# Seven-product (Winograd) form for one column block of the normed SwiGLU up-projections

A Trainium2 kernel in Tile, reviewed for correctness before it was run.

## The reference

~~~python
import math
import jax, jax.numpy as jnp
from jax import lax
import numpy as np
D_MODEL = 1024
BATCH = 1
SEQ = 256
DEPTH = 2
CHUNK = 128
N_SGU_GROUPS = 8
SGU_WIDTH = D_MODEL
SGU_GROUP = SGU_WIDTH // N_SGU_GROUPS
DIFF_HEAD_DIM = 64
N_DIFF_HEADS = D_MODEL // (2 * DIFF_HEAD_DIM)
DIFF_QK_WIDTH = N_DIFF_HEADS * 2 * DIFF_HEAD_DIM
DIFF_V_WIDTH = N_DIFF_HEADS * 2 * DIFF_HEAD_DIM
Q_BLOCK = 128
ROPE_THETA = 10000.0
N_BRANCH = 2
IN_WIDTH = 2 * SGU_WIDTH + 2 * DIFF_QK_WIDTH + DIFF_V_WIDTH + N_BRANCH * D_MODEL
SPLITS = [SGU_WIDTH, 2 * SGU_WIDTH, 2 * SGU_WIDTH + DIFF_QK_WIDTH,
          2 * SGU_WIDTH + 2 * DIFF_QK_WIDTH,
          2 * SGU_WIDTH + 2 * DIFF_QK_WIDTH + DIFF_V_WIDTH]
D_FF = 2816
ALPHA = (2.0 * DEPTH) ** 0.25
BETA = (8.0 * DEPTH) ** -0.25
LN_EPS = 1e-5
kernel_name = "hybrid_sgu_diffattn_macaron_deepnorm"
def _lambda_init(layer):
    return 0.8 - 0.6 * math.exp(-0.3 * layer)
def _layernorm(x, g, b):
    xf = x.astype(jnp.float32)
    mu = jnp.mean(xf, axis=-1, keepdims=True)
    var = jnp.mean(jnp.square(xf - mu), axis=-1, keepdims=True)
    y = (xf - mu) * lax.rsqrt(var + LN_EPS)
    return (y * g.astype(jnp.float32) + b.astype(jnp.float32)).astype(x.dtype)
def _rmsnorm(x, g):
    xf = x.astype(jnp.float32)
    y = xf * lax.rsqrt(jnp.mean(jnp.square(xf), axis=-1, keepdims=True) + LN_EPS)
    return (y * g.astype(jnp.float32)).astype(x.dtype)
def _swiglu(x, w1, w3, w2):
    return (jax.nn.silu(x @ w1) * (x @ w3)) @ w2
def _rope(x, cos, sin):
    c = cos[None, :, None, None, :]
    s = sin[None, :, None, None, :]
    xf = x.astype(jnp.float32)
    x1, x2 = jnp.split(xf, 2, axis=-1)
    out = jnp.concatenate([x1 * c - x2 * s, x2 * c + x1 * s], axis=-1)
    return out.astype(x.dtype)
def _chunked_sgu(u, v, g, b, w_s, b_s):
    bsz, seq, _ = v.shape
    v = _layernorm(v, g, b)
    n_chunks = seq // CHUNK
    vb = v.reshape(bsz, n_chunks, CHUNK, N_SGU_GROUPS, SGU_GROUP)
    causal = jnp.tril(jnp.ones((CHUNK, CHUNK), dtype=bool))
    w = jnp.where(causal[None], w_s, jnp.zeros((), w_s.dtype))
    s = jnp.einsum('gtr,bnrgc->bntgc', w, vb) + b_s.T[None, None, :, :, None]
    return u * s.reshape(bsz, seq, SGU_WIDTH).astype(u.dtype)
def _diff_attention(q, k, v, lam):
    bsz, seq = q.shape[:2]
    n_blocks = seq // Q_BLOCK
    qb = q.reshape(bsz, n_blocks, Q_BLOCK, N_DIFF_HEADS, 2, DIFF_HEAD_DIM).swapaxes(0, 1)
    k_pos = jnp.arange(seq)
    scale = DIFF_HEAD_DIM ** -0.5
    neg = jnp.finfo(jnp.float32).min
    def one_block(args):
        q_blk, i = args
        s = jnp.einsum('bqhmd,bkhmd->bhmqk', q_blk, k).astype(jnp.float32) * scale
        q_pos = i * Q_BLOCK + jnp.arange(Q_BLOCK)
        mask = k_pos[None, :] <= q_pos[:, None]
        s = jnp.where(mask, s, neg)
        p = jax.nn.softmax(s, axis=-1)
        a = p[:, :, 0] - lam * p[:, :, 1]
        return jnp.einsum('bhqk,bkhe->bqhe', a.astype(v.dtype), v)
    out = lax.map(one_block, (qb, jnp.arange(n_blocks)))
    return out.swapaxes(0, 1).reshape(bsz, seq, N_DIFF_HEADS, 2 * DIFF_HEAD_DIM)
def _mixer(x, layer, w_in, gate_b, sgu_ln_g, sgu_ln_b, sgu_w, sgu_b, lam, diff_ln_g,
           w_branch, w_out, cos, sin):
    bsz, seq, _ = x.shape
    z = x @ w_in
    u, v, q, k, val, gates = jnp.split(z, SPLITS, axis=-1)
    u = jax.nn.gelu(u, approximate=False)
    v = jax.nn.gelu(v, approximate=False)
    h_a = _chunked_sgu(u, v, sgu_ln_g, sgu_ln_b, sgu_w, sgu_b)
    q = _rope(q.reshape(bsz, seq, N_DIFF_HEADS, 2, DIFF_HEAD_DIM), cos, sin)
    k = _rope(k.reshape(bsz, seq, N_DIFF_HEADS, 2, DIFF_HEAD_DIM), cos, sin)
    val = val.reshape(bsz, seq, N_DIFF_HEADS, 2 * DIFF_HEAD_DIM)
    lam_init = _lambda_init(layer)
    lf = lam.astype(jnp.float32)
    lam_full = (jnp.exp(jnp.sum(lf[0] * lf[1])) - jnp.exp(jnp.sum(lf[2] * lf[3]))
                + lam_init)
    o = _diff_attention(q, k, val, lam_full)
    o = _rmsnorm(o, diff_ln_g) * (1.0 - lam_init)
    h_b = o.reshape(bsz, seq, DIFF_V_WIDTH)
    g = jax.nn.sigmoid(gates.reshape(bsz, seq, N_BRANCH, D_MODEL) + gate_b)
    m = g[:, :, 0] * (h_a @ w_branch[0]) + g[:, :, 1] * (h_b @ w_branch[1])
    return m @ w_out
def setup_inputs(seed: int = 0) -> dict:
    key = jax.random.key(seed)
    ks = jax.random.split(key, 20)
    f32 = jnp.float32
    nrm = lambda k, shape, s: jax.random.normal(k, shape, f32) * s
    x = jax.random.normal(ks[0], (BATCH, SEQ, D_MODEL), f32)
    w_in = nrm(ks[1], (DEPTH, D_MODEL, IN_WIDTH), D_MODEL ** -0.5)
    gate_b = nrm(ks[2], (DEPTH, N_BRANCH, D_MODEL), 0.02)
    sgu_ln_g = 1.0 + nrm(ks[3], (DEPTH, SGU_WIDTH), 0.02)
    sgu_ln_b = nrm(ks[4], (DEPTH, SGU_WIDTH), 0.02)
    sgu_w = nrm(ks[5], (DEPTH, N_SGU_GROUPS, CHUNK, CHUNK), CHUNK ** -0.5)
    sgu_b = 1.0 + nrm(ks[6], (DEPTH, N_SGU_GROUPS, CHUNK), 0.02)
    lam = nrm(ks[7], (DEPTH, 4, DIFF_HEAD_DIM), 0.1)
    diff_ln_g = 1.0 + nrm(ks[8], (DEPTH, 2 * DIFF_HEAD_DIM), 0.02)
    w_branch = jnp.concatenate([
        nrm(ks[9], (DEPTH, 1, SGU_WIDTH, D_MODEL), BETA * SGU_WIDTH ** -0.5),
        nrm(ks[10], (DEPTH, 1, DIFF_V_WIDTH, D_MODEL), BETA * DIFF_V_WIDTH ** -0.5)], axis=1)
    w_out = nrm(ks[11], (DEPTH, D_MODEL, D_MODEL), BETA * D_MODEL ** -0.5)
    ffn_w1 = nrm(ks[12], (DEPTH, 2, D_MODEL, D_FF), D_MODEL ** -0.5)
    ffn_w3 = nrm(ks[13], (DEPTH, 2, D_MODEL, D_FF), D_MODEL ** -0.5)
    ffn_w2 = nrm(ks[14], (DEPTH, 2, D_FF, D_MODEL), BETA * D_FF ** -0.5)
    ln_g = 1.0 + nrm(ks[15], (DEPTH, 3, D_MODEL), 0.02)
    ln_b = nrm(ks[16], (DEPTH, 3, D_MODEL), 0.02)
    return {"x": x, "w_in": w_in, "gate_b": gate_b, "sgu_ln_g": sgu_ln_g,
            "sgu_ln_b": sgu_ln_b, "sgu_w": sgu_w, "sgu_b": sgu_b, "lam": lam,
            "diff_ln_g": diff_ln_g, "w_branch": w_branch, "w_out": w_out,
            "ffn_w1": ffn_w1, "ffn_w3": ffn_w3, "ffn_w2": ffn_w2,
            "ln_g": ln_g, "ln_b": ln_b}
def reference(x, w_in, gate_b, sgu_ln_g, sgu_ln_b, sgu_w, sgu_b, lam, diff_ln_g,
              w_branch, w_out, ffn_w1, ffn_w3, ffn_w2, ln_g, ln_b):
    seq = x.shape[1]
    pos = jnp.arange(seq, dtype=jnp.float32)
    inv_freq = ROPE_THETA ** (-jnp.arange(0, DIFF_HEAD_DIM, 2, dtype=jnp.float32) / DIFF_HEAD_DIM)
    ang = pos[:, None] * inv_freq[None, :]
    cos, sin = jnp.cos(ang), jnp.sin(ang)
    for l in range(DEPTH):
        h = _swiglu(x, ffn_w1[l, 0], ffn_w3[l, 0], ffn_w2[l, 0])
        x = _layernorm(ALPHA * x + 0.5 * h, ln_g[l, 0], ln_b[l, 0])
        h = _mixer(x, l, w_in[l], gate_b[l], sgu_ln_g[l], sgu_ln_b[l], sgu_w[l], sgu_b[l],
                   lam[l], diff_ln_g[l], w_branch[l], w_out[l], cos, sin)
        x = _layernorm(ALPHA * x + h, ln_g[l, 1], ln_b[l, 1])
        h = _swiglu(x, ffn_w1[l, 1], ffn_w3[l, 1], ffn_w2[l, 1])
        x = _layernorm(ALPHA * x + 0.5 * h, ln_g[l, 2], ln_b[l, 2])
    return x
_drawn_inputs = setup_inputs
def setup_inputs(seed=0):
    import zlib
    import numpy as np
    out = dict(_drawn_inputs(seed))
    spreads = {}
    factors = {'gate_b': 8.0,
     'sgu_ln_g': 161.768,
     'sgu_ln_b': 161.522,
     'sgu_b': 96.049,
     'lam': 3.78,
     'diff_ln_g': 33.259}
    for name, (base, spread) in spreads.items():
        noise = np.random.default_rng([zlib.crc32(name.encode()), seed]).standard_normal(out[name].shape)
        drawn = base * np.exp(spread * noise) if base else spread * noise
        out[name] = __import__('jax').numpy.asarray(drawn.astype(out[name].dtype))
    for name, factor in factors.items():
        out[name] = (out[name] * factor).astype(out[name].dtype)
    return out
~~~

## The kernel before

This version passed the check below.

Parts that the change does not touch are left out, as marked.

~~~python
import math
from contextlib import ExitStack, contextmanager, nullcontext
import numpy as np
import concourse.bass as bass
import concourse.tile as tile
from concourse import mybir
from concourse._compat import with_exitstack
from concourse.masks import make_causal_mask, make_identity
F32 = mybir.dt.float32
F32R = mybir.dt.float32r
BF16 = mybir.dt.bfloat16
I32 = mybir.dt.int32
U16 = mybir.dt.uint16
AF = mybir.ActivationFunctionType
ALU = mybir.AluOpType
AX = mybir.AxisListType
P = 128
D = 1024
T = 256
NT = T // P
KT = D // P
DEPTH = 2
DFF = 2816
FT = DFF // P
NB = 5
FB = 4 * NB
FA = FB - 4
HEADS = 8
HD = 64
GROUPS = 8
ALPHA = (2.0 * DEPTH) ** 0.25
EPS = 1e-5
CH = 2048
HC = CH // 2
NEG = -1e30
TAIL = 8
ROPE_THETA = 10000.0
STEP = 1000
WARM = 37
BIG = 3e38
RAW, HL = 4, 8
RSQRT_START = -554050368.0
# ... lines 43 to 45 left out
def trunk(ctx, tc, x, xT, w13a, w13b, w2, wb, wqk, wu, wg, wgr, wbr, wbrr, wo, gateb, gatebr, sgug, sgub, sguwT, sgubias, lam, diffg,
          lng, lnb, lngT, lnbT, cosT, sinT, out):
    nc = tc.nc
    V, A, G, PE = nc.vector, nc.scalar, nc.gpsimd, nc.tensor
    ctx.enter_context(tc.manual_schedule(engines={mybir.EngineType.PE}))
    const = ctx.enter_context(tc.tile_pool(name="const", bufs=1))
    raw_pool = ctx.enter_context(tc.tile_pool(name="raw", bufs=RAW))
    hi_pool = ctx.enter_context(tc.tile_pool(name="hi", bufs=HL))
    lo_pool = ctx.enter_context(tc.tile_pool(name="lo", bufs=HL))
    xs = ctx.enter_context(tc.tile_pool(name="xs", bufs=2))
    act = ctx.enter_context(tc.tile_pool(name="act", bufs=26))
    res = ctx.enter_context(tc.tile_pool(name="res", bufs=2))
    tmp = ctx.enter_context(tc.tile_pool(name="tmp", bufs=2))
    small = ctx.enter_context(tc.tile_pool(name="small", bufs=3))
    psum = ctx.enter_context(tc.tile_pool(name="psum", bufs=4, space=bass.MemoryType.PSUM))
# ... lines 61 to 64 left out
    def bank():
        return psum.tile([P, 512], F32, tag="main", name=name("bank"))
    def side_bank():
        return psum.tile([P, 512], F32, tag="side", name=name("sbank"))
    def slots(s, n, dtype=F32):
        return [act.tile([P, 512], dtype, tag="slot", name=name(s)) for _ in range((n + 1) // 2)]
    def view(tiles, per=2):
        return lambda k: tiles[k // per][:, (k % per) * T : (k % per + 1) * T]
    def both(k):
        return x_cat[k // 4][:, k % 4]
    def parts(f):
        return (lambda k: f(k)[:, :T]), (lambda k: f(k)[:, T:])
    def t512(s, n=3):
        return tmp.tile([P, 512], F32, tag="main", name=name(s), bufs=n)
    def s512(s, n=4):
        return tmp.tile([P, 512], F32, tag="side", name=name(s), bufs=n)
    def sm(s, n, dtype=F32, bufs=2):
        return small.tile([P, n], dtype, tag=f"{s}{n}", name=name(s), bufs=bufs)
# ... lines 83 to 94 left out
    tasks = []
    def beat(w):
        clock[0] += w
        for task in list(tasks):
            if task[0] <= clock[0]:
                turn(task)
    def turn(task):
        try:
            task[0] = clock[0] + next(task[1])
        except StopIteration:
            tasks.remove(task)
    def beside(task, delay):
        tasks.append([clock[0] + delay, task])
    def finish_tasks():
        while tasks:
            for task in list(tasks):
                turn(task)
    gate, behind_norm, sooner = [], [None], []
    latest, added, emptied, silu, turned_by, loaded, spread = [None, None], [None], [None], [None], [None], [None], [None]
    def behind(ins):
        return tc.issue_after(ins) if ins is not None else nullcontext()
    def stream(src, width=CH, sub=HC, lent=(), after=(None, None), pool=()):
        step()
        raw = raw_pool.tile([P, CH], F32, tag="raw", name=name("raw"))
        for g in gate:
            g[0] -= 1
        while len(gate) > 1 and gate[1][0] < 0:
            gate.pop(0)
        with behind(gate[0][1] if gate and gate[0][0] < 0 else None):
            loaded[0] = nc.sync.dma_start(raw[:, :width], src).ins
        out = []
        first = sooner.pop() if sooner else latest
        for o in range(0, width, HC):
            eng = G if o // HC in pool else V
            if o // HC in lent:
                hi, lo = ([act.tile([P, 512], F32R, tag="slot", name=name(n)) for _ in range(2)] for n in ("lhi", "llo"))
                at = [(hi[j], lo[j]) for j in range(2)]
            else:
                hi = hi_pool.tile([P, HC], F32R, tag="hi", name=name("whi"))
                lo = lo_pool.tile([P, HC], F32R, tag="lo", name=name("wlo"))
                at = [(hi[:, p : p + sub], lo[:, p : p + sub]) for p in range(0, HC, sub)]
            for p, (h, w) in zip(range(0, HC, sub), at):
                r = raw[:, o + p : o + p + sub]
                with behind(first[0]):
                    A.activation(h, r, AF.Copy)
                with behind(after[o // HC] or (first[1] if eng is V else None)):
                    eng.tensor_tensor(out=w, in0=r, in1=h.bitcast(F32), op=ALU.subtract)
            out.append((hi, lo))
        return out
    def planes(v):
        return v.bitcast(U16).rearrange("p (w c) -> p w c", w=2)
    def numbers(v):
        return v.bitcast(U16).rearrange("p (c w) -> p w c", w=2)
    def parted(src, out):
        for w in range(2):
            G.tensor_copy(out=planes(out)[:, w], in_=numbers(src)[:, w])
    def moved(src, out):
        return nc.sync.dma_start(out.bitcast(U16).rearrange("p (k t) -> p k t", t=P), src.bitcast(U16),
                                 transpose=True).ins
    def joined(src, out, eng):
        for w in range(2):
            eng.tensor_copy(out=numbers(out)[:, w], in_=planes(src)[:, w])
    def transposed(src, out, via, lead, first, second, eng):
        if lead:
            yield lead
        with behind(behind_norm[0] if lead else None):
            parted(src, out)
        yield first
        with behind(loaded[0]):
            moved(out, via)
        yield second
        joined(via, out, eng)
    def split(hi, lo, src, eng=V, after=(None, None)):
        with behind(after[0]):
            a = A.activation(hi, src, AF.Copy).ins
        with behind(after[1]):
            return a, eng.tensor_tensor(out=lo, in0=src, in1=hi.bitcast(F32), op=ALU.subtract).ins
    def rsqrt(v, eps):
        ve, y = sm("ve", 1), sm("yi", 1, I32)
        V.tensor_scalar(out=ve, in0=v, scalar1=eps, scalar2=None, op0=ALU.add)
        V.tensor_scalar(out=y, in0=ve.bitcast(I32), scalar1=-0.5, scalar2=RSQRT_START, op0=ALU.mult, op1=ALU.add)
        y = y.bitcast(F32)
        for e in (-26 / 27, -8 / 9, -2 / 3):
            a, z = sm("nwa", 1), sm("nwy", 1)
            V.tensor_scalar(out=a, in0=y, scalar1=y, scalar2=ve, op0=ALU.mult, op1=ALU.mult)
            V.tensor_scalar(out=z, in0=a, scalar1=3.0 * 2.0 ** e, scalar2=y, op0=ALU.subtract, op1=ALU.mult)
            y = z
        return y
    def rsqrt4(v, scale):
        ve, y = sm("ve", 4), sm("yi", 4, I32)
        G.tensor_scalar(out=ve, in0=v, scalar1=scale, scalar2=None, op0=ALU.mult)
        G.tensor_scalar(out=y, in0=ve.bitcast(I32), scalar1=-0.5, scalar2=RSQRT_START, op0=ALU.mult, op1=ALU.add)
        y = y.bitcast(F32)
        for e in (-26 / 27, -8 / 9, -2 / 3):
            a, z = sm("nwa", 4), sm("nwy", 4)
            G.tensor_tensor(out=a, in0=y, in1=y, op=ALU.mult)
            G.tensor_tensor(out=a, in0=a, in1=ve, op=ALU.mult)
            G.tensor_scalar(out=a, in0=a, scalar1=3.0 * 2.0 ** e, scalar2=None, op0=ALU.subtract)
            G.tensor_tensor(out=z, in0=a, in1=y, op=ALU.mult)
            y = z
        return y
    def three(ps, xh, xl, w_hi, w_lo, start, stop):
        for n, (w, xx) in enumerate([(w_hi, xh), (w_lo, xh), (w_hi, xl)]):
            PE.matmul(ps, xx, w, start=start and n == 0, stop=stop and n == 2)
    def gemm_a2(srcs, xc, zs, rs=lambda: s512("r"), scale=1.0):
        b, got = [], []
        for src in srcs:
            got += stream(src)
            for hi, _ in got[-2:]:
# ... lines 204 to 206 left out
                beat(0.65)
        for n, (_, lo) in enumerate(got):
            s = slice(n % 2 * T, (n % 2 + 1) * T)
            if n % 2 == 0:
                r, z = rs(), zs(n // 2)
            for k in range(KT):
                PE.matmul(b[n][:, :T], lo[:, k * P : (k + 1) * P], xc(k)[:, :T], start=False, stop=k == KT - 1)
            emptied[0] = A.activation(r[:, s], b[n][:, T:], AF.Copy, scale=scale).ins
            if scale == 1.0:
                a = V.tensor_tensor(out=z[:, s], in0=b[n][:, :T], in1=r[:, s], op=ALU.add)
            else:
                a = V.scalar_tensor_tensor(out=z[:, s], in0=b[n][:, :T], scalar=scale, in1=r[:, s], op0=ALU.mult,
                                           op1=ALU.add)
            added[0] = a.ins
            beat(0.35)
            if n % 2:
                yield n // 2, z
    def rows_b(ps, t, k0, piece, xh, xl, kts, c0=0, n=512, first=0):
        hi, lo = piece
        for j in range(2):
            k, o = k0 + j, j * 512 + c0
            wh, wl = (w[j][:, c0 : c0 + n] if isinstance(w, list) else w[:, o : o + n] for w in (hi, lo))
            three(ps[:, :n], xh(k)[:, t * P : (t + 1) * P], xl(k)[:, t * P : (t + 1) * P], wh, wl,
                  k == first, k == (first - 1) % kts)
        beat(n / 1024)
    def gemm_b(src, kts, xh, xl, done, tail=4, last=()):
        blocks = [[(bank(), c, n) for c, n in (last if t else ()) or ((0, 512),)] for t in range(NT)]
        held = []
        for c in range(0, kts, 4):
            nk = min(4, kts - c)
            for i, piece in enumerate(stream(src[:, c * 512 : (c + nk) * 512], nk * 512)):
                k = c + 2 * i
                if k >= kts - tail:
                    held.append((k, piece))
                    continue
                for t in range(NT):
                    for ps, o, n in blocks[t]:
                        rows_b(ps, t, k, piece, xh, xl, kts, o, n)
        for t in range(NT):
            for ps, o, n in blocks[t]:
                for k, piece in held:
                    rows_b(ps, t, k, piece, xh, xl, kts, o, n)
                done(t, ps[:, :n], o, n)
    def gemm_b2(srcs, xh, xl, done, norm=None, second=(0, 1), each=None):
        lent, after = [()] * 4, [(None, None)] * 4
        if norm:
            lent = [(0, 1), (0,), (), ()]
            after[1:3] = (None, None if norm.front == 1 else norm.ends[0]), [norm.ends[0]] * 2
        ps = [[bank() for _ in range(2)] for _ in range(NT)]
        got = [[None] * 4 for _ in range(2)]
        for t in range(NT):
            order = second if t else (0, 1)
            for c in order:
                if norm:
                    norm.ready(t, c)
                    after[3] = [norm.ends[1]] * 2
                for m in range(2):
                    n = 2 * c + m
                    if t == 0:
                        got[m][2 * c : 2 * c + 2] = stream(srcs[m][:, c * CH : (c + 1) * CH], sub=512, lent=lent[n],
                                                           after=after[n], pool=(1,) if norm and norm.front == 1 and n == 1 else ())
                    for i in range(2 * c, 2 * c + 2):
                        rows_b(ps[t][m], t, 2 * i, got[m][i], xh, xl, KT, first=order[0] * KT // 2)
                    if each and c == order[1]:
                        each(t, m, ps[t][m])
            with behind(latest[0] if t == 0 else None):
                done(t, ps[t])
    def gemm_first(srcs, done):
        step()
        ps = [[bank() for _ in range(2)] for _ in range(NT)]
        raw = [[raw_pool.tile([P, CH], F32, tag="raw", name=name("raw")) for _ in range(2)] for _ in range(2)]
        for k0, nk in ((0, 1), (1, 1), (2, 1), (3, 1), (4, 2), (6, 2)):
            xr = slots("xraw", 2)[0][:, : nk * T]
            nc.sync.dma_start(xr, xT[:, k0 * T : (k0 + nk) * T])
            c, k = k0 // 4, k0 % 4
            if nk == 2 or k % 2 == 0:
                w = [[p.tile([P, HC], F32R, tag=n, name=name("w" + n)) for p, n in ((hi_pool, "hi"), (lo_pool, "lo"))]
                     for _ in range(2)]
            for m in range(2):
                (A if k0 + m == 0 else nc.sync).dma_start(raw[c][m][:, k * 512 : (k + nk) * 512],
                                                          srcs[m][:, k0 * 512 : (k0 + nk) * 512])
            x = x_cat[c][:, k : k + nk]
            split(x[:, :, :T], x[:, :, T:], xr.rearrange("p (k t) -> p k t", k=nk))
            ws = [[[v[:, (k + j) % 2 * 512 : (k + j) % 2 * 512 + 512] for v in w[m]] for m in range(2)]
                  for j in range(nk)]
            for j in range(nk):
                for m in range(2):
                    split(*ws[j][m], raw[c][m][:, (k + j) * 512 : (k + j + 1) * 512])
            end = k0 + nk == KT
            for ts in ((0,), (1,)) if end else ((0, 1),):
                for j in range(nk):
                    for m in range(2):
                        hi, lo = ws[j][m]
                        for y, o in ((hi, 0), (hi, T), (lo, 0)):
                            for t in ts:
                                PE.matmul(ps[t][m], x[:, j, o + t * P : o + (t + 1) * P], y,
                                          start=k0 + j == 0 and o == 0 and y is hi,
                                          stop=k0 + j == KT - 1 and y is lo)
                        beat(0.25 * len(ts))
                if end:
                    done(ts[0], ps[ts[0]])
    warm = const.tile([P, P], BF16, name="warm")
    V.memset(warm, 0.0)
    A.activation(sm("first", 1), warm[:, :1], AF.Silu)
    b = side_bank()
    for _ in range(WARM):
        PE.matmul(b[:, :P], warm, warm, start=True, stop=True)
    x_cat = [xs.tile([P, 4, 512], F32R, tag="x", name=name("x")) for _ in range(2)]
    ident = const.tile([P, P], F32, name="ident")
    make_identity(nc, ident)
    mask = const.tile([P, T], F32, name="mask")
    cos_t = const.tile([P, T], F32, name="cos_t")
    sin_t = const.tile([P, T], F32, name="sin_t")
    dgs = const.tile([P, DEPTH], F32, name="dgs")
    gbh = const.tile([P, DEPTH, 2, KT], F32, name="gbh")
    ln_g, ln_b = (const.tile([P, DEPTH, 3, KT], F32, name=n) for n in ("ln_g", "ln_b"))
    neg_lam = []
    x_tok = [res.tile([P, D], F32, tag="y", name=name("xtok")) for _ in range(NT)]
    def setup(after):
        G.memset(mask[:, :P], 0.0)
        make_causal_mask(nc, mask[:, P:], NEG)
        lam_t = s512("lam").rearrange("p (l f d) -> p l f d", l=DEPTH, f=4)
        for dst, src in ((x_tok[0], x[:P, :]), (x_tok[1], x[P:, :]), (cos_t, cosT), (sin_t, sinT), (dgs, diffg),
                         (gbh, gateb), (ln_g, lngT), (ln_b, lnbT), (lam_t, lam.partition_broadcast(P))):
            first = dst
            while len(first.shape) > 2:
                first = first[:, 0]
            V.tensor_copy(first[:, :1], after)
            G.dma_start(dst, src)
        yield 12
        with behind(added[0]):
            V.tensor_scalar(out=gbh, in0=gbh, scalar1=0.5, scalar2=None, op0=ALU.mult)
        pr = s512("lampr").rearrange("p (l f d) -> p l f d", l=DEPTH, f=4)[:, :, :2]
        for j in range(2):
            with behind(added[0]):
                V.tensor_tensor(out=pr[:, :, j], in0=lam_t[:, :, 2 * j], in1=lam_t[:, :, 2 * j + 1], op=ALU.mult)
        ls = const.tile([P, DEPTH, 2], F32, name="ls")
        V.tensor_reduce(out=ls, in_=pr, op=ALU.add, axis=AX.X)
        A.activation(ls, ls, AF.Exp)
        for l in range(DEPTH):
            nl = const.tile([P, 1], F32, name=f"neg_lam{l}")
            V.tensor_scalar(out=nl, in0=ls[:, l, 1:2], scalar1=ls[:, l, 0:1], scalar2=-lambda_init(l),
                            op0=ALU.subtract, op1=ALU.add)
            neg_lam.append(nl)
            with behind(added[0]):
                V.tensor_scalar(out=dgs[:, l : l + 1], in0=dgs[:, l : l + 1], scalar1=1.0 - lambda_init(l),
                                scalar2=None, op0=ALU.mult)
    def bc_load(src, after):
        t = res.tile([P, D], F32, tag="bc", name=name("bc"), bufs=2)
        V.tensor_copy(t[:, :1], after)
        spread[0] = G.dma_start(t, src.partition_broadcast(P)).ins
        return t
    class Norm:
        def __init__(self, l, i, scale, eps, after, last=False):
            self.scale, self.eps, self.last, self.done, self.front = scale, eps, last, set(), i
            self.ends, self.xhi, self.xlo = [None] * NT, {}, {}
            self.gT, self.bT = (v[:, l, i] for v in (ln_g, ln_b))
            self.y = x_tok
            self.group = 256 if last else 512
            self.st = [sm("st", D // self.group * 6, bufs=2) for _ in range(NT)]
            self.g, self.b = bc_load(lng[l, i], after), bc_load(lnb[l, i], after)
            if last:
                A.activation(self.g, self.g, AF.Copy, scale=-0.5)
                self.minus = s512("minus")
                A.activation(self.minus[:, :P], ident, AF.Copy, scale=-1.0)
                self.eps_t = self.minus[:, 2 * P : 2 * P + 1]
                V.memset(self.eps_t, eps)
                with behind(silu[0]):
                    A.activation(sm("first", 1), mask[:, :1], AF.Sqrt)
            else:
                self.via = []
                self.x = [xs.tile([P, 4, 512], F32R, tag="x", name=name("x")) for _ in range(2)]
        def part(self, t, c, ps):
            s = slice(c, c + ps.shape[1])
            with behind(self.xlo.get((0, 0)) if c else None):
                V.scalar_tensor_tensor(out=self.y[t][:, s], in0=self.y[t][:, s], scalar=self.scale, in1=ps,
                                       op0=ALU.mult, op1=ALU.add)
            for o in range(s.start, s.stop, self.group):
                g = o // self.group * 6
                V.bn_stats(out=self.st[t][:, g : g + 6], in_=self.y[t][:, o : o + self.group])
            if self.last and t == NT - 1 and s.stop < D:
                V.tensor_tensor(out=self.y[t][:, s], in0=self.y[t][:, s], in1=self.g[:, s], op=ALU.mult)
        def finish(self, t, waits):
# ... lines 390 to 392 left out
            if not self.last:
# ... lines 394 to 397 left out
                for h in (0, 1) if t else (1, 0):
                    s = halves[h]
                    with behind(self.ends[t]):
                        self.ends[t] = V.tensor_scalar(out=y[:, s], in0=y[:, s], scalar1=mv[:, 0:1], scalar2=r,
                                                       op0=ALU.subtract, op1=ALU.mult).ins
                    if t:
                        self.ends[t] = self.plane(V, t, h, 1)
                if t == 0:
                    self.via.append(s512("nvia"))
                    for w in range(2):
                        self.ends[t] = self.plane(V, 0, 1, w)
                    beside(self.turned(waits), 0)
                else:
# ... lines 411 to 414 left out
            ve, sd, r, a = (sm(n, 1) for n in ("ve", "nwy", "nwa", "nwy"))
            G.tensor_scalar(out=ve, in0=mv[:, 1:2], scalar1=self.eps, scalar2=None, op0=ALU.add)
            A.activation(sd, mv[:, 1:2], AF.Sqrt, bias=self.eps_t)
            rows = [y[:, s] for s in cuts]
            if t == NT - 1:
                rows[1:] = [side_bank()[:, : s.stop - s.start] for s in cuts[1:]]
                for b, s in zip(rows[1:], cuts[1:]):
                    PE.matmul(b, ident, y[:, s], start=True, stop=False)
                diag = self.minus[:, P : 2 * P]
                A.activation(diag, self.minus[:, :P], AF.Copy, scale=mv[:, 0:1])
                for b, s in zip(rows[1:], cuts[1:]):
                    PE.matmul(b, diag, self.g[:, s], start=False, stop=True)
            for s in cuts[: 1 if t == NT - 1 else 3]:
                V.scalar_tensor_tensor(out=y[:, s], in0=y[:, s], scalar=mv[:, 0:1], in1=self.g[:, s],
                                       op0=ALU.subtract, op1=ALU.mult)
            V.reciprocal(out=r, in_=sd)
            V.tensor_scalar(out=a, in0=r, scalar1=r, scalar2=ve, op0=ALU.mult, op1=ALU.mult)
            V.tensor_scalar(out=r, in0=a, scalar1=3.0, scalar2=r, op0=ALU.subtract, op1=ALU.mult)
            for n, (s, v) in enumerate(zip(cuts, rows)):
                V.scalar_tensor_tensor(out=y[:, s], in0=v, scalar=r, in1=self.b[:, s], op0=ALU.mult, op1=ALU.add)
                (nc.sync, A)[n % 2].dma_start(out[t * P : (t + 1) * P, s], y[:, s])
        def plane(self, eng, t, h, w):
            p, y = planes(self.via[2 * t + h - 1])[:, w], numbers(self.y[t][:, h * 512 : (h + 1) * 512])[:, w]
            return (A.activation(p, y, AF.Copy) if eng is A else eng.tensor_copy(out=p, in_=y)).ins
        def turned(self, wait):
            yield wait
            b = side_bank()
            for k in range(4):
                PE.transpose(b[:, k * P : (k + 1) * P], self.y[0][:, k * P : (k + 1) * P], ident)
            self.affine(0, 0, b, s512("xf"), (4,))
            yield 9
            yield from self.tokens(0)
        def tokens(self, t):
            with behind(added[0] if self.front else self.xlo[1, 1]):
                for v, op in ((self.g, ALU.mult), (self.b, ALU.add)):
                    V.tensor_tensor(out=self.y[t], in0=self.y[t], in1=v, op=op)
            yield 0
        def sent(self):
            two = [s512("ntwo")]
            with behind(loaded[0]):
                gate.append([3, moved(self.via[0], two[0])])
            yield 0.2
            self.affine(0, 1, self.via[0], self.via[0], (2, 2), two[0])
            with soon():
                for h in range(2):
                    self.plane(A, 1, h, 0)
            yield 0.4
            two += [s512("ntwo") for _ in range(2)]
            for h in range(2):
                last = moved(self.via[1 + h], two[1 + h])
            gate.append([2, last])
            yield 0.7
            self.affine(1, 0, self.via[1], self.via[1], (1, 1, 2), two[1])
            yield 1.7
            self.affine(1, 1, self.via[2], self.via[2], (2, 2), two[2])
        def affine(self, t, h, src, xf, pieces, two=None):
            self.done.add((t, h))
            k = 0
            with soon():
                for n in pieces:
                    if two is not None and k % 2 == 0:
                        for w in range(2):
                            i, o = planes(two)[:, w, k * P : (k + 2) * P], numbers(src)[:, w, k * P : (k + 2) * P]
                            if (t, h) == (1, 0):
                                V.tensor_copy(out=o, in_=i)
                            elif w:
                                behind_norm[0] = G.tensor_copy(out=o, in_=i).ins
                            else:
                                A.activation(o, i, AF.Copy)
                    for j in range(k, k + n):
                        s, f = slice(j * P, (j + 1) * P), slice(h * 4 + j, h * 4 + j + 1)
                        A.activation(xf[:, s], src[:, s], AF.Identity, scale=self.gT[:, f], bias=self.bT[:, f])
                    hi, lo = (self.x[h][:, k : k + n, o + t * P : o + (t + 1) * P] for o in (0, T))
                    last = split(hi, lo, xf[:, k * P : (k + n) * P].rearrange("p (k t) -> p k t", k=n),
                                 G if (t, h) == (0, 1) else V)
                    k += n
            self.xhi[t, h], self.xlo[t, h] = last
            if (t, h) == (1, 1):
                latest[:] = last
                sooner.append((self.xhi[0, 1], self.xlo[1, 0]))
        def ready(self, t, h):
            assert (t, h) in self.done, (t, h)
        def close(self):
            nonlocal x_cat
            if not self.last:
                x_cat = self.x
            return self
    def ffn(l, f, i, norm, last=False):
        xh, xl = parts(both)
        h_hi = [act.tile([P, 512], F32R, tag="slot", name=name("hhi")) for _ in range(FT // 2)]
        h_lo = [act.tile([P, 512], F32R, tag="slot", name=name("hlo")) for _ in range(FT // 2)]
        hh, hl = view(h_hi), view(h_lo)
        def front(n, wait):
            def done(t, ps):
                pool, tag = ((act, "val"), (res, "bc"))[n % 2]
                p = pool.tile([P, D], F32, tag=tag, name=name("planes"), bufs=2).rearrange("p (w c) -> p w c", w=2)
                s = p[:, 1]
                with behind(norm.xhi[1, 0] if norm and (n, t) == (0, 0) else None):
                    silu[0] = A.activation(s, ps[0], AF.Silu).ins
                added[0] = V.tensor_tensor(out=s, in0=s, in1=ps[1], op=ALU.mult).ins
                beside(turned(n, t, s, p, wait[t]), 0)
                if norm is None and (n, t) == (1, 0):
                    beside(setup(s[:, :1]), 0)
            return done
        def turned(n, t, s, p, wait):
            lead = 3.5 if n == 0 and norm else 0
            yield from transposed(s, p[:, 0], p[:, 1], lead, wait - lead, 0.6, G)
            x = p[:, 0].rearrange("p (k t) -> p k t", k=4)
            yield 0.6
            for j in range(2):
                k = (n * 4 if n < NB - 1 else FT - 4) // 2 + j
                hi, lo = (v[k].rearrange("p (k t) -> p k t", k=2)[:, :, t * P : (t + 1) * P] for v in (h_hi, h_lo))
                f = x[:, 2 * j : 2 * j + 2]
                with behind(silu[0]):
                    A.activation(hi, f, AF.Copy)
                with behind(added[0]):
                    V.tensor_tensor(out=lo, in0=f, in1=hi.bitcast(F32), op=ALU.subtract)
        for n in range(NB):
            srcs = [w13b[l, f, m * NB + n] for m in range(2)]
            if n == 0 and norm is None:
                gemm_first(srcs, front(n, (10.3, 10.3)))
            else:
                gemm_b2(srcs, xh, xl, front(n, (13.3, 10.3)), norm=norm if n == 0 else None)
        for j in range(FA, FT - 4, 2):
            for m, z in gemm_a2([w13a[l, f, j - FA + m] for m in range(2)], both, lambda m: t512("silu")):
                s = z[:, :T]
                silu[0] = A.activation(s, s, AF.Silu).ins
                V.tensor_tensor(out=s, in0=s, in1=z[:, T:], op=ALU.mult)
                split(hh(j + m), hl(j + m), s)
        ln = Norm(l, i, 2.0 * ALPHA, 4.0 * EPS, s[:, :1], last)
        gemm_b(w2[l, f, 0], FT, hh, hl, lambda t, p, c, n: ln.part(t, 0, p))
        def done(t, p, c, n):
            ln.part(t, 512 + c, p)
            if c + n == 512:
                ln.finish(t, 1.9)
        gemm_b(w2[l, f, 1], FT, hh, hl, done, tail=14, last=((0, 256), (256, 256)) if last else ())
        return ln.close()
    def mixer(l, i, norm):
        xh, xl = parts(both)
        V_, VAL_ = 0, 1
        val = [act.tile([P, 2, 512], F32, tag="val", name=name("val"), bufs=2) for _ in range(NT)]
        def got_val(t, ps):
            for h in range(2):
                with behind(norm.xhi[1, 0]):
                    A.activation(val[t][:, h], ps[h], AF.Copy)
        gemm_b2([wb[l, VAL_, 0], wb[l, VAL_, 1]], xh, xl, got_val, norm=norm)
        hb = slots("hb", 2 * KT, F32R)
        def rope(src, scale):
            (_, z), = gemm_a2([src], both, lambda m: slots("z", 2)[0], lambda: t512("r"), scale)
            sw, r = t512("swap"), slots("qk", 2)[0]
            for h in range(2):
                nc.sync.dma_start(sw[h::2, :], z[1 - h :: 2, :])
            r3, z3, s3 = (v.rearrange("p (j t) -> p j t", j=2) for v in (r, z, sw))
            c, s = (v.unsqueeze(1).to_broadcast([P, 2, T]) for v in (cos_t, sin_t))
            V.tensor_tensor(out=r3, in0=z3, in1=c, op=ALU.mult)
            turned_by[0] = G.tensor_tensor(out=s3, in0=s3, in1=s, op=ALU.mult).ins
            def rest():
                with behind(added[0]):
                    V.tensor_tensor(out=r, in0=r, in1=sw, op=ALU.add)
                yield 0
            beside(rest(), 1.55)
            return r
        def attend(hp, qT, kT):
            mx, sums = sm("mx", 8), sm("sums", 8)
            c4 = sm("c", 4)
            rc = sm("rc", 4)
            def rows(z, m, j, o, n):
                return z[m * HD : (m + 1) * HD, j * T + o : j * T + o + n]
            def scores(t):
                nk = (t + 1) * P
                banks = [side_bank() for _ in range(2)]
                for j in range(2):
                    for m in range(2):
                        PE.matmul(banks[m][:, j * nk : (j + 1) * nk], rows(qT, m, j, t * P, P), rows(kT, m, j, 0, nk),
                                  start=True, stop=True)
                return banks
            def exps(t, banks):
                nk = (t + 1) * P
                pp = []
                for m in range(2):
                    o = m * 4 + t * 2
                    p = s512("pp", 4)[:, : 2 * nk]
                    for j in range(2):
                        s, a = slice(j * nk, (j + 1) * nk), slice(o + j, o + j + 1)
                        V.tensor_tensor_reduce(out=p[:, s], in0=banks[m][:, s], in1=mask[:, T - nk :], scale=-1.0,
                                               scalar=BIG, op0=ALU.add, op1=ALU.min, accum_out=mx[:, a])
                        A.activation(p[:, s], p[:, s], AF.Exp, bias=mx[:, a], scale=-1.0, accum_out=sums[:, a])
                    pp.append(p)
                return pp
            def less(t, pp, out):
# ... lines 605 to 682 left out
        def gate_rows(br):
            gr = [slots("gr", 2)[0] for _ in range(NT)]
            grow.append(gr)
            def done(t, ps, c, n):
                added[0] = V.tensor_tensor(out=gr[t], in0=ps, in1=gbias[:, br * 512 : (br + 1) * 512], op=ALU.add).ins
                emptied[0] = A.activation(gr[t], gr[t], AF.Tanh, scale=0.5).ins
# ... lines 689 to 709 left out
        vg = [act.tile([P, 2, 512], F32, tag="val", name=name("vg"), bufs=2) for _ in range(NT)]
# ... lines 711 to 760 left out
        def branch_rows(br, h):
            def done(t, ps, c, n):
                g = grow[br][t]
                a = V.scalar_tensor_tensor(out=g, in0=g, scalar=1.0, in1=ps, op0=ALU.add, op1=ALU.mult)
# ... lines 765 to 813 left out
_INS = ["x", "xT", "w13a", "w13b", "w2", "wb", "wqk", "wu", "wg", "wgr", "wbr", "wbrr", "wo", "gateb", "gatebr", "sgug",
        "sgub", "sguwT", "sgubias", "lam", "diffg", "lng", "lnb", "lngT", "lnbT", "cosT", "sinT"]
def _layout(i):
    c = np.ascontiguousarray
    L = DEPTH
# ... lines 819 to 868 left out
    for k, a, b in (("cosT", cs, cs), ("sinT", -sn, sn)):
        o[k] = c(np.tile(np.stack([a, b], axis=1).reshape(HD, T), (2, 1)))
    return o
def kernel(**inputs):
# ... lines 873 to 877 left out
    for n in _INS:
        a = np.ascontiguousarray(arrays[n])
        feed[f"in_{n}"] = a
        args.append(nc.dram_tensor(f"in_{n}", a.shape, mybir.dt.from_np(a.dtype), kind="ExternalInput").ap())
    out = nc.dram_tensor("out_x", (T, D), F32, kind="ExternalOutput").ap()
# ... lines 883 to 887 left out
~~~

## The change

For block `n == 2` of each FFN that follows a norm, the 2×2 block product of activations and weights is computed with seven half-size products instead of eight, which takes PE time off the FFN. The norm task forms the four activation sums from its fp32 rows in place and splits them into hi/lo planes held in spare `slot` tiles. The weight differences are formed in place in the raw tiles. `gemm_seven` accumulates in three side banks, keeps intermediate sums in four `part` tiles and hands the results to the same `front` callback.

~~~diff
--- before.py
+++ after.py
@@ -112,17 +112,20 @@
     gate, behind_norm, sooner = [], [None], []
     latest, added, emptied, silu, turned_by, loaded, spread = [None, None], [None], [None], [None], [None], [None], [None]
     def behind(ins):
         return tc.issue_after(ins) if ins is not None else nullcontext()
-    def stream(src, width=CH, sub=HC, lent=(), after=(None, None), pool=()):
+    def fetch(src, width=CH):
         step()
         raw = raw_pool.tile([P, CH], F32, tag="raw", name=name("raw"))
         for g in gate:
             g[0] -= 1
         while len(gate) > 1 and gate[1][0] < 0:
             gate.pop(0)
         with behind(gate[0][1] if gate and gate[0][0] < 0 else None):
             loaded[0] = nc.sync.dma_start(raw[:, :width], src).ins
+        return raw
+    def stream(src, width=CH, sub=HC, lent=(), after=(None, None), pool=()):
+        raw = fetch(src, width)
         out = []
         first = sooner.pop() if sooner else latest
         for o in range(0, width, HC):
             eng = G if o // HC in pool else V
@@ -270,8 +273,59 @@
                     if each and c == order[1]:
                         each(t, m, ps[t][m])
             with behind(latest[0] if t == 0 else None):
                 done(t, ps[t])
+    def pieces(raw):
+        out = []
+        for o in range(0, CH, HC):
+            hi = hi_pool.tile([P, HC], F32R, tag="hi", name=name("whi"))
+            lo = lo_pool.tile([P, HC], F32R, tag="lo", name=name("wlo"))
+            split(hi, lo, raw[:, o : o + HC])
+            out.append((hi, lo))
+        return out
+    def differ(out, a, b):
+        for o in range(0, CH, HC):
+            V.tensor_tensor(out=out[:, o : o + HC], in0=a[:, o : o + HC], in1=b[:, o : o + HC], op=ALU.subtract)
+    def gemm_seven(srcs, sums, done):
+        x11, x12, x22 = ((lambda k, o, h=h, t=t: x_cat[h][:, k, o + t * P : o + (t + 1) * P])
+                         for t, h in ((0, 0), (0, 1), (1, 1)))
+        s1, s2, s3, s4 = (lambda k, o, v=v: v[bool(o)][:, k * P : (k + 1) * P] for v in sums)
+        bx, by, bz = (side_bank() for _ in range(3))
+        def product(ps, x, w, first):
+            for k in range(KT // 2):
+                hi, lo = (v[:, k % 2 * 512 : k % 2 * 512 + 512] for v in w[k // 2])
+                for n, (y, o) in enumerate(((hi, 0), (lo, 0), (hi, T))):
+                    PE.matmul(ps, x(k, o), y, start=first and k == n == 0, stop=k == KT // 2 - 1 and n == 2,
+                              skip_group_check=True)
+                beat(0.25)
+        def kept(ps):
+            v = s512("part")
+            A.activation(v, ps, AF.Copy)
+            return v
+        (w11, w21), (w12, w22) = ((s[:, :CH], s[:, CH:]) for s in srcs)
+        w11 = fetch(w11)
+        product(bx, x11, pieces(w11), True)
+        w12 = fetch(w12)
+        differ(w11, w12, w11)
+        product(bz, s1, pieces(w11), True)
+        a, z = kept(bx), kept(bz)
+        w22 = fetch(w22)
+        differ(w11, w22, w11)
+        product(bx, s2, pieces(w11), False)
+        b = kept(bx)
+        product(bz, s4, pieces(w22), False)
+        w21 = fetch(w21)
+        differ(w12, w22, w12)
+        product(bx, s3, pieces(w12), False)
+        c = kept(bx)
+        product(by, x12, pieces(w21), True)
+        differ(w11, w21, w11)
+        V.tensor_tensor(out=a, in0=by, in1=a, op=ALU.add)
+        V.tensor_tensor(out=b, in0=bz, in1=b, op=ALU.add)
+        done(0, (a, b))
+        V.tensor_tensor(out=c, in0=c, in1=z, op=ALU.add)
+        product(bx, x22, pieces(w11), False)
+        done(1, (bx, c))
     def gemm_first(srcs, done):
         step()
         ps = [[bank() for _ in range(2)] for _ in range(NT)]
         raw = [[raw_pool.tile([P, CH], F32, tag="raw", name=name("raw")) for _ in range(2)] for _ in range(2)]
@@ -358,9 +412,9 @@
         return t
     class Norm:
         def __init__(self, l, i, scale, eps, after, last=False):
             self.scale, self.eps, self.last, self.done, self.front = scale, eps, last, set(), i
-            self.ends, self.xhi, self.xlo = [None] * NT, {}, {}
+            self.ends, self.xhi, self.xlo, self.rows = [None] * NT, {}, {}, {}
             self.gT, self.bT = (v[:, l, i] for v in (ln_g, ln_b))
             self.y = x_tok
             self.group = 256 if last else 512
             self.st = [sm("st", D // self.group * 6, bufs=2) for _ in range(NT)]
@@ -466,10 +520,14 @@
             yield 0.7
             self.affine(1, 0, self.via[1], self.via[1], (1, 1, 2), two[1])
             yield 1.7
             self.affine(1, 1, self.via[2], self.via[2], (2, 2), two[2])
+            if self.front:
+                yield 4
+                yield from self.seven()
         def affine(self, t, h, src, xf, pieces, two=None):
             self.done.add((t, h))
+            self.rows[t, h] = xf
             k = 0
             with soon():
                 for n in pieces:
                     if two is not None and k % 2 == 0:
@@ -491,8 +549,16 @@
             self.xhi[t, h], self.xlo[t, h] = last
             if (t, h) == (1, 1):
                 latest[:] = last
                 sooner.append((self.xhi[0, 1], self.xlo[1, 0]))
+        def seven(self):
+            x11, x12, x21, x22 = (self.rows[v] for v in ((0, 0), (0, 1), (1, 0), (1, 1)))
+            self.sums = [slots("sum", 4, F32R) for _ in range(4)]
+            for v, (out, a, b, op) in zip((0, 2, 1, 3), ((x22, x21, x22, ALU.add), (x21, x11, x21, ALU.subtract),
+                                                         (x11, x22, x11, ALU.subtract), (x12, x12, x11, ALU.subtract))):
+                V.tensor_tensor(out=out, in0=a, in1=b, op=op)
+                split(*self.sums[v], out)
+                yield 1
         def ready(self, t, h):
             assert (t, h) in self.done, (t, h)
         def close(self):
             nonlocal x_cat
@@ -532,8 +598,10 @@
         for n in range(NB):
             srcs = [w13b[l, f, m * NB + n] for m in range(2)]
             if n == 0 and norm is None:
                 gemm_first(srcs, front(n, (10.3, 10.3)))
+            elif n == 2 and norm:
+                gemm_seven(srcs, norm.sums, front(n, (10.3, 10.3)))
             else:
                 gemm_b2(srcs, xh, xl, front(n, (13.3, 10.3)), norm=norm if n == 0 else None)
         for j in range(FA, FT - 4, 2):
             for m, z in gemm_a2([w13a[l, f, j - FA + m] for m in range(2)], both, lambda m: t512("silu")):
~~~

## The check

The check is the build for the chip, then a run in the instruction-level simulator with its race detector on. The run must end, and the outputs must be finite and agree with the reference within bounds. The ways it can end:

A. it passes
B. a data race: two accesses to the same memory (SBUF, PSUM or DRAM) that nothing orders, a PSUM bank conflict among them
C. a semaphore race: a wait that different increments can meet, or an increment or clear that is not ordered with a wait and can change what the wait sees
D. deadlock or hang: instructions wait on each other for ever, whether the build finds the cycle, the simulator stops, or the run times out
E. NaN or inf turns up in an output or on the way
F. wrong values: finite, but they differ from the reference by more than the check allows
G. a read of memory that was never written or still holds another tile's data, or an access out of bounds
H. the build refuses the kernel: no space, an operand or instruction that the hardware rules do not allow, or a check of the builder such as low-precision accumulation
I. the chip stops the program with an error

## The review, before the run

**Algebra: safe.** `seven` gives S1=x21+x22, S3=x11−x21, S2=S1−x11 and S4=x12−S2, in an order that suits the in-place writes. The weights become T1=w12−w11, T2=w22−T1, T3=w22−w12 and finally w21−T2=−T4. The outputs are P1+P2, (P1+P6)+(P5+P3), (P1+P6+P7)−P4 and (P1+P6+P7)+P5, which are the four blocks.

**Shapes and dtypes: safe.** Each raw chunk is 4 k-tiles × 512 columns. `w[k // 2]` with `k % 2 * 512` indexes it correctly. The sums are F32R pairs written through `split`. The hi/lo three-term scheme is kept, so the added rounding is small.

**PSUM: safe.** `bx`, `by` and `bz` use 3 of 4 side banks. Only the first product in a bank has `start`. The `kept` reads do not change written-bits, so the later `False` products accumulate. Every `tensor_tensor` has at most one PSUM input.

**Raw, hi/lo and slot tiles: safe.** There are four raw tiles in four slots. Each product uses 2 of 8 hi and 2 of 8 lo. When `seven` writes the sums, the `slot` tag holds at most 12 lent plus 8 sums, under 26; this FFN's `h_hi` and `h_lo` tiles are first written later.

**`norm.sums` exists in time: safe.** `ready(1, 1)` forces the last affine by beat 6 of block 0. Adding 4 and three 1s puts S4 at 13 or earlier, and `gemm_seven` starts at 16.

**`side` tag of `tmp`, 4 slots: doubtful.** `self.rows` now keeps `xf` and all three `via` tiles alive until `seven`, while `sent` still needs `ntwo` tiles. `xf`, `via[0]` and `ntwo` come from `s512`. If `via[1]` and `via[2]` do too (their allocation is not shown), four rows fill the tag and `ntwo` can never start.

**`bc` tag of `res`, 2 slots: least trust.** Odd blocks take their `planes` tile there, so block 3 reuses block 1's slots. Trace order follows `beat`. Taking 0 as the start of block 0:
- A `gemm_b2` is 16 × 0.5 = 8 beats. `gemm_seven` is 7 × 1 = 7.
- Block 1 calls `done(0)` at 12 and `done(1)` at 16.
- Block 2 now ends at 23 instead of 24, so block 3 calls `done(0)` at 27 instead of 28.

Block 1, t=0 has wait 13.3. `parted` is traced at 12.5 and the task is next due at 25.8. `moved` is traced at 26.0 (next due 26.6), `joined` at 27.0 (next due 27.6), and the hi/lo copies that read `p` at 28.0. Block 1, t=1 starts at 16.25 with wait 10.3. It reaches `moved` at 27.0, `joined` at 28.0 and its copies at 29.0.

Before the change, the t=0 copies were traced in the beat to 28.0, just ahead of block 3's `done(0)`. The 13.3 wait fits a distance of 16 beats with nothing to spare, and the distance is now 15.

At 27.0, block 3's Silu is therefore the first write of a third `bc` tile while both slots are still owned. It also becomes `silu[0]`. At 28.0 block 1 traces `with behind(silu[0]): A.activation(hi, f, AF.Copy)`, which queues that read of the old tile behind block 3's Silu. The Silu needs the slot, the slot needs that read, and the read must issue after the Silu. The t=1 tile has the same cycle at 29.0, so neither slot frees. The `behind(added[0])` subtract is tied to block 3's multiply in the same way.

Block 2 → 4 in `val` was retuned and closes: 22.25 + 10.3 leads to copies at 35.0, in the beat just before `done(0)` of block 4 at 35. Block 0 → 2 is safe too: copies at 20.0, `done(0)` at 22. But 1 → 3 was left at the old wait. The slot-allocating scheduler should find this cycle at build.

Chances: A 6%, B 1%, C 1%, D 86%, E 1%, F 2%, G 1%, H 2%, I 0%.

Forecast: D.

## The result

The version deadlocked.

~~~text
DeadlockException: Deadlock detected!
Tile planes_967_5009 (needed by I-5010, InstActivation from kernel.py::579) is waiting for a slot of tag 'bc' of pool 'res' (bufs=2); all of that tag's slots are held by planes_900_4642, planes_901_4698.
Tile bank_969_5075 (needed by I-5093, InstMatmult from kernel.py::201) is waiting for a slot of tag 'main' of pool 'psum' (bufs=4); all of that tag's slots are held by bank_943_4895, bank_944_4896, bank_945_4897, bank_946_4898.
Tile whi_996_5257 (needed by I-5259, InstActivation from kernel.py::142) is waiting for a slot of tag 'hi' of pool 'hi' (bufs=8); all of that tag's slots are held by whi_974_5081, whi_976_5087, whi_979_5109, whi_981_5115, whi_984_5136, whi_986_5142, whi_989_5165, whi_991_5171.
Tile raw_1031_5459 (needed by I-5460, InstDMACopy from kernel.py::124) is waiting for a slot of tag 'raw' of pool 'raw' (bufs=4); all of that tag's slots are held by raw_1002_5285, raw_1021_5387, raw_1026_5425, raw_995_5255.
If the tiles on a line above must be live at the same time, raise bufs= for their tag or give some of them another tag.
  line 951, in kernel: with tile.TileContext(nc) as tc:
~~~

## The repair

A later version passed the same check. Against the failing version:

~~~diff
--- before.py
+++ after.py
@@ -596,19 +596,20 @@
                 with behind(added[0]):
                     V.tensor_tensor(out=lo, in0=f, in1=hi.bitcast(F32), op=ALU.subtract)
         for n in range(NB):
             srcs = [w13b[l, f, m * NB + n] for m in range(2)]
             if n == 0 and norm is None:
                 gemm_first(srcs, front(n, (10.3, 10.3)))
             elif n == 2 and norm:
                 gemm_seven(srcs, norm.sums, front(n, (10.3, 10.3)))
             else:
-                gemm_b2(srcs, xh, xl, front(n, (13.3, 10.3)), norm=norm if n == 0 else None)
+                early = norm is not None and n == 1
+                gemm_b2(srcs, xh, xl, front(n, (13.3 - early, 10.3 - early)), norm=norm if n == 0 else None)
         for j in range(FA, FT - 4, 2):
             for m, z in gemm_a2([w13a[l, f, j - FA + m] for m in range(2)], both, lambda m: t512("silu")):
                 s = z[:, :T]
                 silu[0] = A.activation(s, s, AF.Silu).ins
                 V.tensor_tensor(out=s, in0=s, in1=z[:, T:], op=ALU.mult)
                 split(hh(j + m), hl(j + m), s)
         ln = Norm(l, i, 2.0 * ALPHA, 4.0 * EPS, s[:, :1], last)
         gemm_b(w2[l, f, 0], FT, hh, hl, lambda t, p, c, n: ln.part(t, 0, p))
         def done(t, p, c, n):
~~~

## Why

**What the change moved.** `front` gives each `planes` tile a place by block parity: `pool, tag = ((act, "val"), (res, "bc"))[n % 2]`, two slots per tag. Block 3 therefore reuses block 1's `bc` slots. The tail of block 1's task, which reads the tile last, is traced a fixed number of beats after block 1's `done`. The change replaced block 2's `gemm_b2` (16 × 0.5 = 8 beats) by `gemm_seven` (28 × 0.25 = 7 beats). It left block 1 at `(13.3, 10.3)`.

**Arithmetic, with 0 at the start of block 0.** Block 1 t=0 calls `done` at 12. `parted` is traced at 12.5 and the task is due at 25.8. `moved` follows at 26.0, `joined` at 27.0 and the hi/lo copies at 28.0. With an 8-beat block 2, block 3's `done(0)` came at 28, after that beat's tasks, so the copies were traced first. With 7 beats it comes at 27. Block 1 t=1 makes its copies at 29.0.

**Code order and the cycle.**
- Block 1's two tiles are written first, in blocks 1's `done(0)` and `done(1)`.
- Block 3's t=0 Silu is traced next, at 27. It is the first write of a third `bc` tile, and it becomes `silu[0]`.
- The holders' last readers are traced after it, at 28.0 and 29.0: `with behind(silu[0]):` / `A.activation(hi, f, AF.Copy)`.

The edge makes those ScalarE copies issue after the Silu. The Silu waits for a slot, and each slot waits for its copies. The subtract under `with behind(added[0]):` is tied in the same way, to block 3's multiply, which reads the Silu's result.

**The message agrees by count.** Line 579 of the failing file is the `silu[0] = A.activation(s, ps[0], AF.Silu).ins` line, counted up from the repair's hunk header. The name numbers run on:
- `gemm_seven` draws 3 banks, 4 raw tiles, 28 weight planes, 4 `part` tiles and 2 `planes` tiles, 41 in all, numbers 902 to 942. So `planes_900` and `planes_901` are block 1's t=0 and t=1.
- Block 3 draws `bank_943` to `bank_946`, then four `stream` calls of 5 names, 947 to 966. So `planes_967` is block 3 t=0.
- `bank_969` is block 4's first bank.

The other three lines are consequences. Block 3's banks are not drained because its Silu cannot run. Block 4's matmuls then lack banks, its weights fill all eight `hi` slots, and later loads fill `raw`.

**The repair.** `early = norm is not None and n == 1` with `13.3 - early` takes one beat off exactly the block that precedes `gemm_seven`. For t=0, `moved` moves to 25.0, `joined` to 26.0 and the copies to 27.0. Those are traced in the beat just before block 3's `done(0)`, so `silu[0]` and `added[0]` still name block 2's instructions. The t=0 slot can be freed and block 3's Silu takes it. This removes the cycle; it does not only silence the check. It still rests on tuned beat numbers: the copies land in the last beat before the Silu, as they did before the change.

By the same arithmetic, `10.3 - early` is not needed to break this cycle. With 10.3 the t=1 copies come at 29.0, behind a Silu that could already use the t=0 slot, and before block 3's `done(1)` at 31. That split was not run.

`self.rows`, `seven` and the rest of `gemm_seven` are unchanged between the failing and the passing version, so none of them is a fault this check finds. Which FFN of the network the message comes from is not settled, because the call sites are left out. It makes no difference to the count.

## On a chip

The build stops with the deadlock, so no program for the chip comes out of this version. The cycle is real in the order the code demands, not a matter of simulator strictness. This rests on the tool message and the code; no run on a chip is shown.

## The review in hindsight

The review was right, in letter and in cause. The deciding step was to work out trace times for the tile that shares slots two blocks later: "The 13.3 wait fits a distance of 16 beats with nothing to spare, and the distance is now 15." It then added the `behind(silu[0])` edge, which turns a late copy into a cycle instead of a delay. The message names the tag, the Silu and the two holders that it predicted.

There is one small slip. For block 0 → 2 it gives "copies at 20.0". With the 0.25 steps of `gemm_seven` the copies fall at 19.5 for t=0 and 20.5 for t=1, both still before `done(0)` at 22, so the conclusion stands.

Its other doubt, the `side` tag of `tmp`, rested on lines left out. The later version passed with that code unchanged, and the deadlock message does not list the tag.

## What to carry to other kernels

When work is placed by a hand-kept clock, shortening one phase shifts everything traced after it relative to tasks started earlier. Recompute, for each tag reused across phases, whether the old tile's last reader is still traced before the new tile's first write. An ordering edge to "the latest" instruction of a kind can change its target when tracing slips by one step. If that target is the instruction waiting for the slot, and no other slot of the tag can be freed without it, the edge closes a cycle. In a deadlock message with several tags, find the one whose waiter explains the others: here the banks, weight planes and raw tiles only backed up behind one `bc` slot.
